# A change to a kernel

A Trainium2 kernel in Tile. Each change is traced through the code before it is run; then its result is given, and at the end why.

## The inputs

From the reference program:

~~~python
D_MODEL = 1024
BATCH = 1
SEQ = 2048
DEPTH = 1
MIX_WIDTH = D_MODEL
S5_WIDTH = D_MODEL // 4
S5_GROUP_DIM = 16
S5_GROUPS = S5_WIDTH // S5_GROUP_DIM
S5_STATE = 64
SSD_INNER = MIX_WIDTH - S5_WIDTH
SSD_HEAD_DIM = 64
SSD_HEADS = SSD_INNER // SSD_HEAD_DIM
SSD_GROUPS = 4
SSD_HPG = SSD_HEADS // SSD_GROUPS
SSD_STATE = 128
SSD_CONV = 4
SSD_CHUNK = 128
SSD_CONV_DIM = SSD_INNER + 2 * SSD_GROUPS * SSD_STATE
IN_COLS = S5_WIDTH + SSD_INNER + SSD_CONV_DIM + SSD_HEADS
MEM_LEN = 256
XA_HEADS = 4
XA_HEAD_DIM = D_MODEL // XA_HEADS
D_FF = 256 * ((8 * D_MODEL // 3 + 255) // 256)
FFN_CONV = 3
NORM_EPS = 1e-6
kernel_name = "hybrid_s5_ssd_xattn_convffn"
~~~

The reference program's inputs, by name, type and shape:

~~~text
x: float32 [1, 2048, 1024]
mem: float32 [1, 256, 1024]
mix_norm_w: float32 [1, 1024]
w_in: float32 [1, 1024, 2828]
s5_lambda_re: float32 [1, 16, 64]
s5_lambda_im: float32 [1, 16, 64]
s5_log_dt: float32 [1, 16]
s5_b_re: float32 [1, 16, 64, 16]
s5_b_im: float32 [1, 16, 64, 16]
s5_c_re: float32 [1, 16, 16, 64]
s5_c_im: float32 [1, 16, 16, 64]
s5_d: float32 [1, 256]
s5_w_glu: float32 [1, 256, 256]
ssd_conv_w: float32 [1, 4, 1792]
ssd_conv_b: float32 [1, 1792]
ssd_dt_bias: float32 [1, 12]
ssd_a_log: float32 [1, 12]
ssd_d: float32 [1, 12]
ssd_norm_w: float32 [1, 768]
w_out: float32 [1, 1024, 1024]
xa_norm_w: float32 [1, 1024]
mem_norm_w: float32 [1, 1024]
xa_wq: float32 [1, 1024, 1024]
xa_wk: float32 [1, 1024, 1024]
xa_wv: float32 [1, 1024, 1024]
xa_wo: float32 [1, 1024, 1024]
ffn_norm_w: float32 [1, 1024]
ffn_w_up: float32 [1, 1024, 5632]
ffn_conv_w: float32 [1, 3, 2816]
ffn_conv_b: float32 [1, 2816]
ffn_w_down: float32 [1, 2816, 1024]
final_norm_w: float32 [1024]
~~~

## The kernel

This version passes the check below. Parts that the changes do not touch are left out, as marked.

~~~python
from contextlib import ExitStack
import numpy as np
import concourse.bass as bass
import concourse.tile as tile
from concourse import mybir
from concourse.masks import make_identity
F32 = mybir.dt.float32
F32R = mybir.dt.float32r
I32 = mybir.dt.int32
AF = mybir.ActivationFunctionType
ALU = mybir.AluOpType
AX = mybir.AxisListType
P = 128
LOG2E = 1.4426950408889634
ROUND = 12582912.0
def flat(a):
    return a.rearrange("p a b -> p (a b)")
def bcol(a, n):
    return a.rearrange("p (a b) -> p a b", b=1).to_broadcast([a.shape[0], a.shape[1], n])
class Kit:
    def __init__(self, tc, cx, n_t, n_raw):
        self.tc, self.nc = tc, tc.nc
        self.V, self.S, self.G, self.TE = tc.nc.vector, tc.nc.scalar, tc.nc.gpsimd, tc.nc.tensor
        ep = cx.enter_context
        self.cp = ep(tc.tile_pool(name="const", bufs=1))
        self.dp = ep(tc.tile_pool(name="dram", bufs=1, space=bass.MemoryType.DRAM))
        self.rp = ep(tc.tile_pool(name="raw", bufs=n_raw))
        self.tp = ep(tc.tile_pool(name="t", bufs=n_t))
        self.pp = ep(tc.tile_pool(name="ps", bufs=8, space=bass.MemoryType.PSUM))
        self.sm = ep(tc.tile_pool(name="small", bufs=4))
        self.fg, self.bg = [], []
        nc = self.nc
        self.ident = self.cp.tile([P, P], F32, name="ident")
        make_identity(nc, self.ident)
        self.m05 = self.cp.tile([P, 1], F32, name="m05")
        nc.vector.memset(self.m05, -0.5)
    def raw(self, n=1024):
        return self.rp.tile([P, n], F32, tag="raw", name="raw")
    def t(self, dt=F32, n=512, p=P):
        return self.tp.tile([p, n], dt, tag="t", name="t")
    def ps(self):
        return self.pp.tile([P, 512], F32, tag="ps", name="ps")
    def step(self, n=1, m=1):
        for lst, k in ((self.fg, n), (self.bg, m)):
            for _ in range(k):
                while lst:
                    try:
                        next(lst[0])
                        break
                    except StopIteration:
                        lst.pop(0)
    def drain(self, bg=False):
        lst = self.bg if bg else self.fg
        while lst:
            try:
                next(lst[0])
            except StopIteration:
                lst.pop(0)
    def halves(self, src, hi, lo):
        self.S.activation(hi, src, AF.Copy)
        self.V.tensor_tensor(lo, src, hi.bitcast(F32), op=ALU.subtract)
    def split(self, src, n=512):
        hi, lo = self.t(F32R, n), self.t(F32R, n)
        self.halves(src, hi, lo)
        return hi, lo
    def split2(self, raw):
        return [self.split(raw[:, 0:512]), self.split(raw[:, 512:1024])]
    def load(self, src):
        raw = self.raw()
        self.nc.sync.dma_start(out=raw, in_=src)
        return raw
    def load2(self, src):
        return self.split2(self.load(src))
    def mm3(self, out, terms, first=True, last=True):
        n = len(terms)
        for i, (lh, ll, rh, rl) in enumerate(terms):
            self.TE.matmul(out, lh, rh, start=first and i == 0, stop=False)
            self.TE.matmul(out, lh, rl, start=False, stop=False)
            self.TE.matmul(out, ll, rh, start=False, stop=last and i == n - 1)
    def rstd(self, out, ss, scale, eps):
        n = out.shape[1]
        self.V.tensor_scalar(out, ss, scale, eps, op0=ALU.mult, op1=ALU.add)
        self.G.tensor_tensor(out, out, self.m05[:, 0:1].to_broadcast([P, n]), op=ALU.pow)
    def norm(self, x, xs, w):
        ss = self.sm.tile([P, 1], F32, tag="ss", name="ss")
        self.S.activation(xs, x, AF.Square, accum_out=ss)
        self.rstd(ss, ss, 1.0 / 1024, 1e-6)
        self.V.scalar_tensor_tensor(xs, x, ss[:, 0:1], w, op0=ALU.mult, op1=ALU.mult)
    def tr4(self, src, hf):
        p = self.ps()
        for q in range(4):
            c = (hf * 4 + q) * 128
            self.TE.transpose(p[:, q * 128:q * 128 + 128], src[:, c:c + 128], self.ident)
        return p
    def exp(self, pool, x, n, tag):
        V = self.V
        def t(nm, dt=F32):
            return pool.tile([P, n], dt, tag=f"{tag}{nm}", name=f"{tag}{nm}")
        r, kf, p, ki = t("r"), t("k"), t("p"), t("i", I32)
        V.tensor_scalar(r, x, -87.0, 88.0, op0=ALU.max, op1=ALU.min)
        V.tensor_scalar(kf, r, LOG2E, ROUND, op0=ALU.mult, op1=ALU.add)
        V.tensor_scalar(kf, kf, ROUND, None, op0=ALU.subtract)
# ... lines 103 to 105 left out
        V.tensor_tensor(p, p, r, op=ALU.mult)
        for c in (1 / 120., 1 / 24., 1 / 6., 0.5, 1.0):
            V.scalar_tensor_tensor(p, p, c, r, op0=ALU.add, op1=ALU.mult)
        V.tensor_scalar(kf, kf, 127.0, None, op0=ALU.add)
        V.tensor_copy(ki, kf)
        V.tensor_scalar(ki, ki, 23, None, op0=ALU.logical_shift_left)
        V.scalar_tensor_tensor(p, p, 1.0, ki.bitcast(F32), op0=ALU.add, op1=ALU.mult)
        return p
class MixerIn:
    def __init__(self, k, cx, a, dram, T):
        self.k, self.a, self.d, self.T, self.NB = k, a, dram, T, T // 512
        nc, tc, V, G = k.nc, k.tc, k.V, k.G
        ep = cx.enter_context
        def pool(nm, bufs):
# ... lines 120 to 125 stand in the diff
        self.cw = c([P, 14, 5], "cw")
        nc.sync.dma_start(out=self.cw, in_=a["ssd_cw"])
        V.tensor_scalar(self.cw, self.cw, 0.5, None, op0=ALU.mult)
        self.dtb = c([12, 1], "dtb")
        nc.sync.dma_start(out=self.dtb, in_=a["ssd_dtb"])
        self.D, self.nw = c([P, 6], "D"), c([P, 6], "nw")
        nc.sync.dma_start(out=self.D, in_=a["ssd_D"])
        nc.sync.dma_start(out=self.nw, in_=a["ssd_nw"])
        V.tensor_scalar(self.nw, self.nw, 0.5, None, op0=ALU.mult)
        al = c([P, 12], "al")
        G.dma_start(out=al, in_=a["ssd_alog"].partition_broadcast(P))
        self.na = c([P, 12], "na")
        V.tensor_scalar(self.na, k.exp(self.sp, al, 12, "ea"), -1.0, None, op0=ALU.mult)
        self.one = c([P, 1], "one")
        V.memset(self.one, 1.0)
        self.tri = c([P, P], "tri")
        V.memset(self.tri, 1.0)
        G.affine_select(out=self.tri, in_=self.tri, pattern=[[1, P]], compare_op=ALU.is_ge, fill=0.0, base=0, channel_multiplier=-1)
# ... lines 144 to 151 left out
        G.affine_select(out=self.last, in_=self.last, pattern=[[0, P]], compare_op=ALU.is_ge, fill=0.0, base=-127, channel_multiplier=1)
# ... lines 153 to 162 left out
        k.halves(wdr, self.wdh, self.wdl)
# ... lines 164 to 166 left out
        for q in self.pk:
            V.memset(q, 0.0)
        self.prev = [self.u() for i in range(2)]
        for q in self.prev:
            V.memset(q, 0.0)
    def u(self, n=384, dt=F32):
# ... lines 173 to 179 stand in the diff
    def norm1_direct(self):
        k = self.k
        hs = [(k.t(F32R), k.t(F32R)) for _ in range(8)]
        for t in range(4):
            xs = self.norm1(t)
            for hf in range(2):
                p = k.tr4(xs, hf)
                for q in range(4):
                    h, l = hs[hf * 4 + q]
                    s, pq = slice(t * 128, t * 128 + 128), p[:, q * 128:q * 128 + 128]
                    k.halves(pq, h[:, s], l[:, s])
        return hs
    def norm1_rest(self):
        k = self.k
        for t in range(4, self.T // 128):
            xs = self.norm1(t)
            yield
            yield
            ht = k.raw()
            for hf in range(2):
                k.S.activation(ht[:, hf * 512:hf * 512 + 512], k.tr4(xs, hf), AF.Copy)
# ... lines 201 to 211 stand in the diff
        self.fetch()
        p = k.ps()
        for part in range(2):
            h, l = w[part]
            k.mm3(p, [(h[:, q * 128:q * 128 + 128], l[:, q * 128:q * 128 + 128], *hs[part * 4 + q]) for q in range(4)], first=part == 0, last=part == 1)
            k.step()
        return p
    def fetch(self):
        if self.order:
            self.ahead.append(self.k.load2(self.a["w_in"][self.order.pop(0)]))
# ... lines 222 to 233 left out
        k.V.scalar_tensor_tensor(xc, th, 1.0, xc, op0=ALU.add, op1=ALU.mult)
        return xc
    def zgate(self, p, i):
# ... lines 237 to 239 left out
        z = self.zp.tile([P, 512], F32, tag=f"z{i}", name="z")
        k.V.scalar_tensor_tensor(z, th, 1.0, p, op0=ALU.add, op1=ALU.mult)
        return z
    def dtprep(self, hs, b):
        k, V, S, TE = self.k, self.k.V, self.k.S, self.k.TE
        p = k.ps()
        k.mm3(p[0:12, :], [(self.wdh[:, q * 12:q * 12 + 12], self.wdl[:, q * 12:q * 12 + 12], *hs[q]) for q in range(8)])
# ... lines 247 to 249 left out
        pt = k.ps()
        for c in range(4):
            TE.transpose(pt[:, c * 12:c * 12 + 12], df[:, c * 128:c * 128 + 128], k.ident[0:12, 0:12])
# ... lines 253 to 258 left out
        V.tensor_scalar(s, e, 2.0, None, op0=ALU.add)
        V.reciprocal(s, s)
        V.tensor_tensor(s, s, e, op=ALU.mult)
        V.tensor_tensor(s2, s, s, op=ALU.mult)
        V.tensor_scalar(q, s2, 1 / 15., 1 / 13., op0=ALU.mult, op1=ALU.add)
        V.tensor_tensor(q, q, s2, op=ALU.mult)
        for c in (1 / 11., 1 / 9., 1 / 7., 1 / 5., 1 / 3.):
            V.scalar_tensor_tensor(q, q, c, s2, op0=ALU.add, op1=ALU.mult)
        V.scalar_tensor_tensor(q, q, 1.0, s, op0=ALU.add, op1=ALU.mult)
        V.tensor_scalar(v, v, 0.0, None, op0=ALU.max)
        dt, da, acs, hr, nacs, E, cd = sm("dt"), sm("da"), sm("acs"), sm("hr", F32R), sm("nacs"), sm("E"), sm("cd")
        V.scalar_tensor_tensor(dt, q, 2.0, v, op0=ALU.mult, op1=ALU.add)
# ... lines 271 to 276 stand in the diff
        pk = self.pk[b % 2]
        V.tensor_copy(hr, acs)
        V.tensor_copy(pk[:, :, 0:12], r4(hr.bitcast(F32)))
        V.tensor_tensor(pk[:, :, 32:44], r4(acs), r4(hr.bitcast(F32)), op=ALU.subtract)
        yield
        pr = k.ps()
        for c in range(4):
            TE.transpose(pr[0:44, c * 128:c * 128 + 128], pk[:, c, :], k.ident)
        rows = k.t(F32R, p=44)
        S.activation(rows, pr[0:44, :], AF.Copy)
        V.tensor_scalar(nacs, acs, -1.0, None, op0=ALU.mult)
        S.activation(E, acs, AF.Exp)
        pc = k.ps()
        TE.matmul(pc[:, 0:48], self.last, acs, start=True, stop=True)
# ... lines 291 to 293 left out
    def ssd(self, b, pr, dd, xs, Bs, Cs, zs, sqacc):
        k, V, S, G, TE = self.k, self.k.V, self.k.S, self.k.G, self.k.TE
        r6 = lambda a: a.rearrange("p (a b) -> p a b", b=64)
        v6 = lambda a, c: bcol(a[:, c * 12 + pr * 6:c * 12 + pr * 6 + 6], 64)
        L = self.lp.tile([P, 4, 6, P], F32, tag="L", name="L")
        for hh in range(6):
            h = pr * 6 + hh
            p = k.ps()
            TE.matmul(p, self.sel[h], dd["rows"], start=True, stop=False)
# ... lines 303 to 309 stand in the diff
            cs = slice(c * 128, c * 128 + 128)
            px = k.ps()
            for i in range(3):
                TE.transpose(px[:, i * 128:i * 128 + 128], xs[i][:, cs], k.ident)
            xdt, xdd = self.u(), self.u()
            V.tensor_tensor(r6(xdt), r6(px[:, 0:384]), v6(dd["dt"], c), op=ALU.mult)
            V.tensor_tensor(r6(xdd), r6(xdt), L[:, c, :, 127:128].to_broadcast([P, 6, 64]), op=ALU.mult)
            pB = k.ps()
            for i in range(2):
                TE.transpose(pB[:, i * 128:i * 128 + 128], Bs[i][:, cs], k.ident)
            Bt = self.u(256)
            S.activation(Bt, pB[:, 0:256], AF.Copy)
            st[c] = [xdt, xdd, Bt]
        def stage_cb(c):
            cs = slice(c * 128, c * 128 + 128)
            pc = k.ps()
            for i in range(2):
                TE.matmul(pc[:, i * 128:i * 128 + 128], Bs[i][:, cs], Cs[i][:, cs], start=True, stop=True)
            M = [self.u() for _ in range(2)]
            for i in range(2):
                m3 = M[i].rearrange("p (h l) -> p h l", h=3)
                V.tensor_tensor(m3, L[:, c, i * 3:i * 3 + 3, :], pc[:, i * 128:i * 128 + 128].rearrange("p (h l) -> p h l", h=1).to_broadcast([P, 3, P]), op=ALU.mult)
            st[c].append(M)
        def stage_y(c):
            cs = slice(c * 128, c * 128 + 128)
            xdt, xdd, Bt, M = st[c]
            po = k.ps()
            for i in range(2):
                o = slice(i * 192, i * 192 + 192)
                TE.matmul(po[:, o], Cs[i][:, cs], self.prev[pr][:, o], start=True, stop=True)
            yo = self.u()
            V.tensor_tensor(r6(yo), r6(po[:, 0:384]), v6(dd["E"], c), op=ALU.mult)
            pS = k.ps()
            for i in range(2):
                o = slice(i * 192, i * 192 + 192)
                TE.matmul(pS[:, o], Bt[:, i * 128:i * 128 + 128], xdd[:, o], start=True, stop=True)
            np_ = self.u()
            V.tensor_tensor(r6(np_), r6(self.prev[pr]), v6(dd["cd"], c), op=ALU.mult)
            V.tensor_tensor(np_, pS[:, 0:384], np_, op=ALU.add)
            self.prev[pr] = np_
            pd = k.ps()
            for h in range(6):
                o = slice(h * 64, h * 64 + 64)
                TE.matmul(pd[:, o], M[h // 3][:, (h % 3) * 128:(h % 3) * 128 + 128], xdt[:, o], start=True, stop=True)
            V.tensor_tensor(yo, pd[:, 0:384], yo, op=ALU.add)
            st[c] = yo
        def stage_out(c):
            cs = slice(c * 128, c * 128 + 128)
            yo = st.pop(c)
            py = k.ps()
            for i in range(3):
                TE.transpose(py[:, i * 128:i * 128 + 128], yo[:, i * 128:i * 128 + 128], k.ident)
            for i in range(3):
                j = pr * 3 + i
                V.scalar_tensor_tensor(gt[i][:, cs], xs[i][:, cs], self.D[:, j:j + 1], py[:, i * 128:i * 128 + 128], op0=ALU.mult, op1=ALU.add)
                V.tensor_tensor(gt[i][:, cs], gt[i][:, cs], zs[j][:, cs], op=ALU.mult)
# ... lines 366 to 380 left out
        for i in range(3):
            j = pr * 3 + i
            if pr == 0 and i == 0:
                S.activation(sqacc, gt[i], AF.Square)
            else:
                sq = k.t()
                S.activation(sq, gt[i], AF.Square)
# ... lines 388 to 402 stand in the diff
        for pr in range(2):
            one += [2 + pr * 3 + i for i in range(3)] + [8 + pr * 3 + i for i in range(3)]
            for i in range(2):
                one += [14 + pr * 2 + i, 18 + pr * 2 + i]
        self.order, self.ahead = one * self.NB, []
        hs = self.norm1_direct()
        self.fetch()
        self.fetch()
# ... lines 411 to 418 stand in the diff
            for i in range(2):
                p = self.proj(hs, i)
                ut = k.t()
                k.S.activation(ut, p, AF.Copy)
                k.nc.scalar.dma_start(out=self.d["u"][i][:, b * 512:b * 512 + 512], in_=ut)
                next(dtp, None)
            for pr in range(2):
                if b == self.NB - 1 and pr == 1:
                    k.bg.append(last)
                for i in range(3):
                    zs[pr * 3 + i] = self.zgate(self.proj(hs, 2 + pr * 3 + i), pr * 3 + i)
                    next(dtp, None)
                xs = [self.conv(self.proj(hs, 8 + pr * 3 + i), pr * 3 + i) for i in range(3)]
# ... lines 432 to 437 stand in the diff
def s5_setup(k, a, d, up, NJ):
    nc, V, G, TE, S = k.nc, k.V, k.G, k.TE, k.S
    sp = d["s5p"]
    sm = lambda nm, dt=F32: sp.tile([P, 16], dt, tag="5" + nm, name=nm)
    def b16(x, n=16):
        return bcol(x, n)
# ... lines 444 to 446 left out
    G.dma_start(out=ld, in_=a["s5_ldt"].partition_broadcast(P))
# ... lines 448 to 454 left out
    x1, ph, kf = sm("x1"), sm("ph"), sm("kf")
    V.tensor_tensor(x1, lr, dt, op=ALU.mult)
    mag = k.exp(sp, x1, 16, "e2")
    V.tensor_tensor(ph, li, dt, op=ALU.mult)
    yield
    V.tensor_scalar(kf, ph, 0.6366197723675814, ROUND, op0=ALU.mult, op1=ALU.add)
    V.tensor_scalar(kf, kf, ROUND, None, op0=ALU.subtract)
# ... lines 462 to 465 left out
    V.tensor_scalar(k0, ki, 1, None, op0=ALU.bitwise_and)
    V.tensor_scalar(k1, ki, 2, None, op0=ALU.bitwise_and)
# ... lines 468 to 473 left out
    V.tensor_tensor(z, ph, ph, op=ALU.mult)
    V.tensor_scalar(s0, z, -1.9515295891e-4, 8.3321608736e-3, op0=ALU.mult, op1=ALU.add)
    V.tensor_tensor(s0, s0, z, op=ALU.mult)
    V.scalar_tensor_tensor(s0, s0, -1.6666654611e-1, z, op0=ALU.add, op1=ALU.mult)
    V.scalar_tensor_tensor(s0, s0, 1.0, ph, op0=ALU.add, op1=ALU.mult)
    V.tensor_scalar(c0, z, 2.443315711809948e-5, -1.388731625493765e-3, op0=ALU.mult, op1=ALU.add)
    V.tensor_tensor(c0, c0, z, op=ALU.mult)
    V.scalar_tensor_tensor(c0, c0, 4.166664568298827e-2, z, op0=ALU.add, op1=ALU.mult)
    V.scalar_tensor_tensor(c0, c0, -0.5, z, op0=ALU.add, op1=ALU.mult)
    V.tensor_scalar(c0, c0, 1.0, None, op0=ALU.add)
    sn, cs = sm("sn"), sm("cs")
    for out, p0, q0, op in ((sn, s0, c0, ALU.add), (cs, c0, s0, ALU.subtract)):
        V.tensor_tensor(out, p0, even, op=ALU.mult)
        V.tensor_tensor(t1, q0, odd, op=ALU.mult)
        V.tensor_tensor(out, out, t1, op=op)
        V.tensor_tensor(out, out, sg, op=ALU.mult)
# ... lines 490 to 493 left out
    V.tensor_tensor(Xr[:, :, 1], mag, cs, op=ALU.mult)
# ... lines 495 to 500 left out
        V.tensor_tensor(xr, br, ar, op=ALU.mult)
        V.tensor_tensor(t, bi, ai, op=ALU.mult)
        V.tensor_tensor(xr, xr, t, op=ALU.subtract)
        V.tensor_tensor(xi, br, ai, op=ALU.mult)
        V.tensor_tensor(t, bi, ar, op=ALU.mult)
        V.tensor_tensor(xi, xi, t, op=ALU.add)
# ... lines 507 to 514 left out
    V.tensor_tensor(den, lr, lr, op=ALU.mult)
    V.tensor_tensor(t1, li, li, op=ALU.mult)
    V.tensor_tensor(den, den, t1, op=ALU.add)
    V.reciprocal(den, den)
    ar, ai = Xr[:, :, 1], Xi[:, :, 1]
    V.tensor_scalar(a1, ar, 1.0, None, op0=ALU.subtract)
# ... lines 521 to 523 left out
        V.tensor_tensor(out, out, t1, op=op)
        V.tensor_tensor(out, out, den, op=ALU.mult)
    big = lambda nm: sp.tile([P, 16, 16], F32, tag="5" + nm, name=nm)
    b1, b2, Ca, Cb, Ba, Bb = (big(n) for n in ("b1", "b2", "Ca", "Cb", "Ba", "Bb"))
    t2 = up(256).rearrange("p (a b) -> p a b", a=16)
# ... lines 529 to 534 left out
    for out, p0, q0, op in ((Ba, b1, b2, ALU.add), (Bb, b2, b1, ALU.subtract)):
        V.tensor_tensor(out, p0, b16(fr), op=ALU.mult)
        V.tensor_tensor(t2, q0, b16(fi), op=ALU.mult)
        V.tensor_tensor(out, out, t2, op=op)
# ... lines 539 to 546 left out
        V.tensor_tensor(o4, m(A), n(X), op=ALU.mult)
        V.tensor_tensor(w4, m(B), n(Y), op=ALU.mult)
        V.tensor_tensor(o, o, w, op=op)
        return o
    def put(dst, src):
        G.dma_start(out=dst.rearrange("g p n -> p g n"), in_=src.rearrange("p (g n) -> p g n", g=4))
    for q in range(4):
        gs = slice(q * 4, q * 4 + 4)
# ... lines 555 to 560 left out
        p = k.ps()
        for i in range(4):
            g = q * 4 + i
            TE.matmul(p[0:16, i * 128:i * 128 + 16], Ba[:, g, :], Ca[:, g, :], start=True, stop=True)
            TE.matmul(p[0:16, i * 128 + 16:i * 128 + 128], Ba[:, g, :], C1[:, i * 128:i * 128 + 112], start=True, stop=True)
# ... lines 566 to 570 left out
        G.memset(Tt, 0.0)
# ... lines 572 to 579 left out
        for w in range(2):
# ... lines 581 to 585 left out
            p = k.ps()
            for i in range(4):
                TE.transpose(p[:, i * 128:i * 128 + 128], WT[:, i * 128:i * 128 + 128], k.ident)
# ... lines 589 to 593 left out
    V.tensor_tensor(r8, mag, mag, op=ALU.mult)
    V.tensor_tensor(r8, r8, r8, op=ALU.mult)
    V.tensor_tensor(r8, r8, r8, op=ALU.mult)
    nst = NJ.bit_length() - 1
    Er, Ei = (sp.tile([P, nst + 3, 16], F32, tag=n, name=n) for n in ("Er", "Ei"))
    V.tensor_copy(Er[:, 0, :], cs)
# ... lines 600 to 602 left out
        V.tensor_tensor(t1, e, f, op=ALU.mult)
        V.tensor_scalar(Ei[:, q + 1, :], t1, 2.0, None, op0=ALU.mult)
        V.tensor_tensor(t1, e, e, op=ALU.mult)
        V.tensor_tensor(u1, f, f, op=ALU.mult)
# ... lines 607 to 630 left out
def stage_s5(k, a, d, T):
    nc, V, S, G, TE = k.nc, k.V, k.S, k.G, k.TE
    NJ = T // 8
    JH = NJ // 128
    with ExitStack() as cx:
        bp = cx.enter_context(k.tc.tile_pool(name="s5big", bufs=12, reuse_waits="tile"))
        big = lambda: bp.tile([P, 1024], F32, tag="b", name="b")
# ... lines 638 to 641 left out
        for jh in range(JH):
# ... lines 643 to 647 left out
            for s in range(0, 8, 2):
# ... lines 649 to 652 left out
                pv = p.rearrange("p (s h g c) -> p s h g c", s=2, h=2, g=8)
                for gh in range(2):
                    o = ut[jh, gh].rearrange("p (g s c) -> p s g c", g=8, s=8)[:, s:s + 2]
                    if gh:
                        S.activation(o, pv[:, :, gh], AF.Copy)
                    else:
                        V.tensor_copy(o, pv[:, :, gh])
# ... lines 660 to 662 left out
        def load(g):
            tab, ww, cct = k.t(), k.t(n=256), k.t(n=384)
            nc.sync.dma_start(out=tab, in_=d["tab"][g].rearrange("p a b -> p (a b)"))
            nc.sync.dma_start(out=ww, in_=d["ww"][g])
            nc.sync.dma_start(out=cct, in_=d["cct"][g])
            kons[g] = (tab, ww, cct)
        def inp(g):
            p = k.ps()
            for jh in range(JH):
                TE.transpose(p[:, jh * 128:jh * 128 + 128], ut[jh, g // 8][:, (g % 8) * 128:(g % 8) * 128 + 128], k.ident)
            us[g] = k.t(n=NJ)
            S.activation(us[g], p[:, 0:NJ], AF.Copy)
        def state(g):
            tab, ww, _ = kons[g]
            p = k.ps()
            for q in range(2):
                TE.matmul(p[:, q * NJ:q * NJ + NJ], ww[:, q * 128:q * 128 + 128], us[g], start=True, stop=True)
# ... lines 680 to 684 left out
            G.memset(p3[:, :, 0:1], 0.0)
            V.tensor_tensor(p3[:, :, 1:NJ + 1], R.rearrange("p (a j) -> p a j", a=1).to_broadcast([P, 2, NJ]), tab.rearrange("p (a j) -> p a j", a=2), op=ALU.mult)
            vs[g] = p3
        def outp(g):
            _, _, cct = kons.pop(g)
            p3, ug = vs.pop(g), us.pop(g)
            if g % 8 == 0:
                for jh in range(JH):
                    yt[jh, g // 8] = big()
            p = k.ps()
            for jh in range(JH):
                js, o = slice(jh * 128, jh * 128 + 128), p[:, jh * 128:jh * 128 + 128]
                TE.matmul(o, ug[:, js], cct[:, 256:384], start=True, stop=False)
                TE.matmul(o, p3[:, 0, js], cct[:, 0:128], start=False, stop=False)
                TE.matmul(o, p3[:, 1, js], cct[:, 128:256], start=False, stop=True)
# ... lines 700 to 703 left out
        def fin(i):
            for jh in range(JH):
                for b in range(2):
                    gf[i, jh * 2 + b] = k.t()
                for t4 in range(2):
                    p = k.ps()
                    for q in range(4):
                        t = t4 * 4 + q
                        TE.transpose(p[:, q * 128:q * 128 + 128], yt[jh, i][:, t * 128:t * 128 + 128], k.ident)
# ... lines 713 to 716 left out
        load(0)
        load(1)
# ... lines 719 to 723 left out
        for g in range(16):
            if g + 2 < 16:
                load(g + 2)
# ... lines 727 to 736 left out
        for b in range(T // 512):
            gs = [k.split(gf[i, b]) for i in range(2)]
            for o in range(2):
                p = k.ps()
                k.mm3(p, [(wgh[:, q * 256 + o * 128:q * 256 + o * 128 + 128], wgl[:, q * 256 + o * 128:q * 256 + o * 128 + 128], *gs[q]) for q in range(2)])
# ... lines 742 to 744 left out
                G.dma_start(out=d["yT"][b * 4:b * 4 + 4, :, o, :].rearrange("c p n -> p c n"), in_=th.rearrange("p (c n) -> p c n", c=4))
                yield
class Memory:
    def __init__(self, k, a, d):
        self.k, self.a, self.d = k, a, d
    def prep(self):
        k, nc = self.k, self.k.nc
        mw = k.raw()
        k.G.dma_start(out=mw, in_=self.a["mem_norm_w"].partition_broadcast(P))
        self.m = [(k.t(F32R), k.t(F32R)) for _ in range(4)]
        for t in range(2):
            x = k.load(self.a["mem"][t * 128:t * 128 + 128, :])
            xs = k.raw()
            k.norm(x, xs, mw)
            yield
            yield
            for hf in range(2):
                p = k.tr4(xs, hf)
                for q in range(2):
                    h, l = (v.rearrange("p (a m) -> p a m", a=2)[:, :, t * 128:t * 128 + 128] for v in self.m[hf * 2 + q])
                    k.halves(p[:, q * 256:q * 256 + 256].rearrange("p (a m) -> p a m", a=2), h, l)
                yield
    def proj(self, name, n=1):
        k = self.k
        out = [(k.t(F32R), k.t(F32R)) for _ in range(4)]
        for dt in range(8):
            w = k.load2(self.a[name][dt])
            p = k.ps()
            o = p[:, 0:256]
            for part in range(2):
                h, l = w[part]
                terms = []
                for q in range(4):
                    mh, ml = self.m[part * 2 + q // 2]
                    s = slice((q % 2) * 256, (q % 2) * 256 + 256)
                    terms.append((h[:, q * 128:q * 128 + 128], l[:, q * 128:q * 128 + 128], mh[:, s], ml[:, s]))
                k.mm3(o, terms, first=part == 0, last=part == 1)
                k.step(n)
            s = slice((dt % 2) * 256, (dt % 2) * 256 + 256)
            k.halves(o, out[dt // 2][0][:, s], out[dt // 2][1][:, s])
        return out
    def scores(self, K, n=1):
        k = self.k
        for h in range(4):
            W = [k.load2(self.a["wqT"][2 * h + q]) for q in range(2)]
            kh, kl = K[h]
            for f2 in range(4):
                p = k.ps()
                for q in range(2):
                    ft = f2 * 2 + q
                    terms = []
                    for e in range(2):
                        wh, wl = W[e][ft // 4]
                        ws, ks = slice((ft % 4) * 128, (ft % 4) * 128 + 128), slice(e * 256, e * 256 + 256)
                        terms.append((wh[:, ws], wl[:, ws], kh[:, ks], kl[:, ks]))
                    k.mm3(p[:, q * 256:q * 256 + 256], terms)
                go = k.t()
                k.S.activation(go, p, AF.Copy)
                k.nc.scalar.dma_start(out=self.d["G"][f2 * 2:f2 * 2 + 2, :, h * 256:h * 256 + 256].rearrange("a p n -> p a n"), in_=go.rearrange("p (a n) -> p a n", a=2))
                k.step(n)
    def values(self, Vt, n=1):
        k = self.k
        for h in range(4):
            W = [k.load2(self.a["wo"][2 * h + q]) for q in range(2)]
            vh, vl = Vt[h]
            for mt in range(2):
                for nh in range(2):
                    p = k.ps()
                    terms = []
                    for e in range(2):
                        s = slice(e * 256 + mt * 128, e * 256 + mt * 128 + 128)
                        terms.append((vh[:, s], vl[:, s], *W[e][nh]))
                    k.mm3(p, terms)
                    vo = k.t()
# ... lines 819 to 825 stand in the diff
    bp = ep(tc.tile_pool(name="bB", bufs=9, reuse_waits="tile"))
    t2p = ep(tc.tile_pool(name="bT", bufs=10, reuse_waits="tile"))
    big = lambda: bp.tile([P, 1024], F32, tag="b", name="b")
    r2 = lambda: t2p.tile([P, 512], F32R, tag="t2", name="t2")
    gp = ep(tc.tile_pool(name="bG", bufs=8, reuse_waits="tile"))
    xaw, ffw = big(), big()
    G.dma_start(out=xaw, in_=a["xa_norm_w"].partition_broadcast(P))
    G.dma_start(out=ffw, in_=a["ffn_norm_w"].partition_broadcast(P))
    def loadw(src):
        return [k.load2(src[kt]) for kt in range(8)]
    def evac(src):
        out = []
        for hf in range(2):
            p = k.tr4(src, hf)
            h, l = r2(), r2()
            k.halves(p, h, l)
            out.append((h, l))
        return out
    def proj(act, W, nh, kts):
        p = k.ps()
        terms = []
        for kt in kts:
            h, l = act[kt // 4]
            s = slice((kt % 4) * 128, (kt % 4) * 128 + 128)
# ... lines 850 to 890 stand in the diff
        ss, rs = (k.sm.tile([P, 1], F32, tag=n, name=n) for n in ("sq", "rq"))
        S.activation(xs, x, AF.Square, accum_out=ss)
        k.rstd(rs, ss, 256.0 / 1024, 256.0 * 1e-6)
        V.tensor_tensor(xs, x, xaw, op=ALU.mult)
        st[t] = [x, rs, evac(xs)]
    def scores(t, mid=None):
        x, rs, act = st[t]
        pe = big()
        mx, su = (k.sm.tile([P, 4], F32, tag=n, name=n) for n in ("mx", "su"))
        for nh in range(2):
            if nh and mid:
                mid()
            p = proj(act, Gw, nh, range(8))
            m2, s2 = mx[:, 2 * nh:2 * nh + 2], su[:, 2 * nh:2 * nh + 2]
            V.tensor_reduce(m2, p.rearrange("p (a b) -> p a b", a=2), axis=AX.X, op=ALU.max)
            V.tensor_scalar(m2, m2, rs[:, 0:1], -1.0, op0=ALU.mult, op1=ALU.mult)
            for j in range(2):
                h = 2 * nh + j
                S.activation(pe[:, h * 256:h * 256 + 256], p[:, j * 256:j * 256 + 256], AF.Exp, bias=mx[:, h:h + 1], scale=rs[:, 0:1], accum_out=su[:, h:h + 1])
            V.reciprocal(s2, s2)
            for j in range(2):
                h = 2 * nh + j
                V.tensor_scalar(pe[:, h * 256:h * 256 + 256], pe[:, h * 256:h * 256 + 256], su[:, h:h + 1], None, op0=ALU.mult)
        st[t] = [x, pe]
    def turn(t):
        st[t][1] = evac(st[t][1])
    def pv(t, mid=None):
        x, act = st[t]
        for nh in range(2):
            if nh and mid:
                mid()
            s = slice(nh * 512, nh * 512 + 512)
            V.tensor_tensor(x[:, s], proj(act, Vw, nh, range(8)), x[:, s], op=ALU.add)
        G.dma_start(out=d["x2"][t * 128:t * 128 + 128, :], in_=x)
        xs = k.raw()
        k.norm(x, xs, ffw)
        st[t] = [xs]
    def h3(t):
        xs, = st.pop(t)
        ht = big()
        for hf in range(2):
# ... lines 932 to 938 stand in the diff
    for t in range(NT):
        if t + 1 < NT:
            scores(t + 1, lambda: turn(t))
        else:
# ... lines 943 to 956 stand in the diff
    nc.sync.dma_start(out=cw, in_=a["ffn_cw"])
    fw = xp.tile([P, 1024], F32, tag="x", name="fw")
# ... lines 959 to 968 stand in the diff
                    r0 = b * BT + t * 128
                    nc.sync.dma_start(out=acc[t], in_=d["x2"][r0:r0 + 128, :])
# ... lines 971 to 983 stand in the diff
            for s in range(2):
                for h in range(NH):
                    p = ps[s][h] = k.ps()
                    terms = []
                    for kt in range(8):
                        wh, wl = wu[s][kt // 4]
                        c = slice((kt % 4) * 128, (kt % 4) * 128 + 128)
                        terms.append((wh[:, c], wl[:, c], *hs[kt][h]))
                    k.mm3(p, terms)
# ... lines 993 to 998 stand in the diff
                V.tensor_scalar(c, gb[h][:, 2:514], cw[:, i, 2:3], cw[:, i, 3:4], op0=ALU.mult, op1=ALU.add)
                for q in (1, 0):
# ... lines 1001 to 1018 stand in the diff
            S.activation(xs, acc[t], AF.Square, accum_out=ss)
# ... lines 1020 to 1029 stand in the diff
        d = dict(h1T=D([T // 512, P, 4096], "h1T"), G=D([8, P, 1024], "Gd"), VW=D([8, P, 1024], "VWd"), u=D([2, P, T], "ud"),
                 yT=D([T // 128, P, 8, 128], "yTd"), x1=D([T, 1024], "x1d"), x2=D([T, 1024], "x2d"), h3T=D([T // 1024, 8, P, 1024], "h3Td"),
                 tab=D([16, P, 2, NJ], "tabd"), ww=D([16, P, 256], "wwd"), cct=D([16, P, 384], "cctd"),
                 rs=k.cp.tile([P, T // 128], F32, name="rs"), r8=k.cp.tile([P, 16], F32, name="r8"))
        mem = Memory(k, a, d)
        with ExitStack() as c2:
            d["s5p"] = c2.enter_context(tc.tile_pool(name="s5p", bufs=1))
            mix = MixerIn(k, c2, a, d, T)
            k.bg.append(s5_setup(k, a, d, mix.u, NJ))
            mix.run(mem.prep())
# ... lines 1040 to 1054 stand in the diff
    cat = np.concatenate
    tiles = lambda w: w.reshape(8, 128, -1, 128).transpose(2, 1, 0, 3).reshape(-1, 128, 1024)
    rows = lambda w: w.reshape(-1, 128, 1024)
    w, wu = z("w_in"), z("ffn_w_up")
    bre, bim, cre, cim = z("s5_b_re").transpose(1, 0, 2), z("s5_b_im").transpose(1, 0, 2), z("s5_c_re").transpose(2, 0, 1), z("s5_c_im").transpose(2, 0, 1)
    o = dict(
# ... lines 1061 to 1063 left out
        wk=tiles(z("xa_wk")), wv=tiles(z("xa_wv")), wqT=rows(z("xa_wq").T), wo=rows(z("xa_wo")), w_out=rows(z("w_out")),
        w_up=wu.reshape(8, 128, 2, 22, 128).transpose(3, 2, 1, 0, 4).reshape(22, 2, 128, 1024), w_down=rows(z("ffn_w_down")),
        ffn_cw=cat([z("ffn_conv_w"), a["ffn_conv_b"]]).reshape(4, 22, 128).transpose(2, 1, 0),
        ssd_cw=cat([z("ssd_conv_w"), a["ssd_conv_b"]]).reshape(5, 14, 128).transpose(2, 1, 0),
        ssd_dtb=z("ssd_dt_bias")[:, None], ssd_alog=z("ssd_a_log"), ssd_D=np.repeat(z("ssd_d"), 64).reshape(6, 128).T, ssd_nw=z("ssd_norm_w").reshape(6, 128).T,
        s5_lre=cat([z("s5_lambda_re").T] * 2), s5_lim=cat([z("s5_lambda_im").T] * 2), s5_ldt=z("s5_log_dt"),
        s5_b1=cat([bre, bim]), s5_b2=cat([bim, bre]), s5_c1=cat([cre, cim]), s5_c2=cat([cim, cre]), s5_dT=z("s5_d").reshape(16, 16).T,
        w_glu=z("s5_w_glu").reshape(2, 128, 256).transpose(1, 0, 2).reshape(128, 512))
    return {n: np.ascontiguousarray(v) for n, v in o.items()}
def kernel(**inputs):
# ... lines 1074 to 1076 left out
    T = a["x"].shape[0]
# ... lines 1078 to 1080 left out
    out = nc.dram_tensor("out", (T, 1024), F32, kind="ExternalOutput").ap()
    with tile.TileContext(nc) as tc:
        trunk(tc, aps, out, T)
    r = _run(nc, [arrays], core_ids=[0])
    return r.results[0]["out"].reshape(1, T, 1024)
~~~

## The check

Each version is built for the chip and then run in the instruction-level simulator with its race detector on. The run must end, and the outputs must be finite and agree with the reference within bounds. A version can fail by a data race, a semaphore race, a deadlock, NaN or inf, wrong values, a read of memory that it has not written, or a refusal by the build. The simulator fills memory that was never written with NaN and refuses most reads of bytes that still belong to an earlier tile. Tile gives a tile its slot at its first write; tiles of one tag take their slots in the order in which the code first writes them, while other ready work may be reordered; a deadlock over slots is found when the kernel is built. The race detector takes semaphore waits and drains, with what follows from them, as order. Queue order serves between TensorE's matmuls and transposes, except in the row-tile case below; on another engine it does not order a compute instruction's write after an earlier compute instruction's read, whatever the distance. It also counts as data races, when nothing orders them, two engines on one PSUM bank and 32-partition quadrant, reads included; two matmuls from different row tiles of one tiling mode into one bank and quadrant; and two Pool instructions in which different Q7 cores both read or both write the same 16 partitions, the cores being counted from each operand's start partition. A wait on an engine's compute instruction covers its earlier compute instructions. Most reads of SBUF or PSUM bytes last written under another tensor's name are refused, padding included.

## Change 1, to the kernel above

~~~diff
--- before.py
+++ after.py
@@ -120,6 +120,10 @@
             return ep(tc.tile_pool(name="a" + nm, bufs=bufs, reuse_waits="tile"))
         self.cp, self.up, self.zp, self.sp, self.lp = pool("C", 1), pool("U", 15), pool("Z", 1), pool("S", 2), pool("L", 1)
         cp = self.cp
+        x3 = flat(self.lp.tile([P, 4, 6, P], F32, tag="L", name="L").rearrange("p c h l -> p c (h l)"))
+        self.x0 = [x3[:, 0:1024], x3[:, 1024:2048], x3[:, 2048:3072], k.raw()]
+        for t in range(4):
+            nc.sync.dma_start(out=self.x0[t], in_=a["x"][t * 128:t * 128 + 128, :])
         c = lambda shape, nm, dt=F32: cp.tile(shape, dt, name=nm)
         self.xw = k.raw()
         G.dma_start(out=self.xw, in_=a["mix_norm_w"].partition_broadcast(P))
@@ -173,7 +177,7 @@
         return self.up.tile([P, n], dt, tag="u", name="u")
     def norm1(self, t):
         k = self.k
-        x = k.load(self.a["x"][t * 128:t * 128 + 128, :])
+        x = self.x0[t] if t < 4 else k.load(self.a["x"][t * 128:t * 128 + 128, :])
         xs = k.raw()
         k.norm(x, xs, self.xw)
         return xs
@@ -201,11 +205,8 @@
                 yield
             b, o = divmod(t * 128, 512)
             k.nc.scalar.dma_start(out=self.d["h1T"][b].rearrange("p (a n) -> p a n", a=8)[:, :, o:o + 128], in_=ht.rearrange("p (a n) -> p a n", a=8))
-    def load_h(self, b):
-        hs = []
-        for c in range(4):
-            hs += self.k.load2(self.d["h1T"][b][:, c * 1024:c * 1024 + 1024])
-        return hs
+    def fetch_h(self, b, cs):
+        return [self.k.load(self.d["h1T"][b][:, c * 1024:c * 1024 + 1024]) for c in cs]
     def proj(self, hs, i):
         k = self.k
         w = self.ahead.pop(0)
@@ -271,6 +272,8 @@
         r4 = lambda a: a.rearrange("p (a b) -> p a b", b=12)
         V.tensor_tensor(r4(da), r4(dt), self.na.rearrange("p (a b) -> p a b", a=1).to_broadcast([P, 4, 12]), op=ALU.mult)
         yield
+        yield
+        yield
         pa = k.ps()
         TE.matmul(pa[:, 0:48], self.tri, da, start=True, stop=True)
         V.tensor_copy(acs, pa[:, 0:48])
@@ -303,7 +306,8 @@
             TE.matmul(p, self.idr, self.mask, start=False, stop=True)
             for c in range(4):
                 S.activation(L[:, c, hh, :], p[:, c * 128:c * 128 + 128], AF.Exp, bias=dd["nacs"][:, c * 12 + h:c * 12 + h + 1])
-            yield
+            if hh % 2:
+                yield
         gt = [k.t() for _ in range(3)]
         st = {}
         def stage_in(c):
@@ -388,15 +392,18 @@
                 V.tensor_tensor(sqacc, sqacc, sq, op=ALU.add)
             S.activation(gt[i], gt[i], AF.Copy, scale=self.nw[:, j:j + 1])
             k.nc.scalar.dma_start(out=self.d["yT"][b * 4:b * 4 + 4, :, 2 + j, :].rearrange("c p n -> p c n"), in_=gt[i].rearrange("p (c n) -> p c n", c=4))
-            yield
+        yield
         if pr == 1:
-            for _ in range(4):
-                yield
-            pq = k.ps()
-            for c in range(4):
-                TE.matmul(pq[:, c:c + 1], sqacc[:, c * 128:c * 128 + 128], self.one, start=True, stop=True)
-            k.rstd(self.d["rs"][:, b * 4:b * 4 + 4], pq[:, 0:4], 0.25 / 768, 1e-6)
-            yield
+            k.bg.insert(0, self.ssq(b, sqacc))
+    def ssq(self, b, sqacc):
+        k = self.k
+        yield
+        yield
+        pq = k.ps()
+        for c in range(4):
+            k.TE.matmul(pq[:, c:c + 1], sqacc[:, c * 128:c * 128 + 128], self.one, start=True, stop=True)
+        k.rstd(self.d["rs"][:, b * 4:b * 4 + 4], pq[:, 0:4], 0.25 / 768, 1e-6)
+        yield
     def run(self, last):
         k = self.k
         one = [0, 1]
@@ -411,8 +418,10 @@
         k.bg.insert(0, self.norm1_rest())
         for b in range(self.NB):
             if b:
-                hs = self.load_h(b)
-            sqacc = self.zp.tile([P, 512], F32, tag="sqa", name="sqa")
+                hs = [pair for raw in hraw for pair in k.split2(raw)]
+                hs += [pair for raw in self.fetch_h(b, (2, 3)) for pair in k.split2(raw)]
+                k.step(4)
+            sqacc = self.zp.tile([P, 512], F32, tag="sqa", name="sqa", bufs=2)
             zs = [None] * 6
             dtp = self.dtprep(hs, b)
             next(dtp)
@@ -432,6 +441,8 @@
                 Bs, Cs = [], []
                 for i in range(2):
                     Bs.append(self.conv(self.proj(hs, 14 + pr * 2 + i), 6 + pr * 2 + i))
+                    if pr == 1 and i == 1 and b + 1 < self.NB:
+                        hraw = self.fetch_h(b + 1, (0, 1))
                     Cs.append(self.conv(self.proj(hs, 18 + pr * 2 + i), 10 + pr * 2 + i))
                 k.drain()
                 k.fg.append(self.ssd(b, pr, self.dd, xs, Bs, Cs, zs, sqacc))
@@ -819,7 +830,7 @@
                     k.S.activation(vo, p, AF.Copy)
                     k.nc.scalar.dma_start(out=self.d["VW"][2 * h + mt][:, nh * 512:nh * 512 + 512], in_=vo)
                     k.step(n)
-def stage_b(k, cx, a, d, T, BT=1024):
+def stage_b(k, cx, a, d, T, early, BT=1024):
     nc, tc, V, S, G = k.nc, k.tc, k.V, k.S, k.G
     NT = T // 128
     ep = cx.enter_context
@@ -850,41 +861,8 @@
             terms.append((h[:, s], l[:, s], *W[kt][nh]))
         k.mm3(p, terms)
         return p
-    W = loadw(a["w_out"])
-    ys = {}
-    def yprep(t):
-        raw = k.load(d["yT"][t].rearrange("p a b -> p (a b)"))
-        act = []
-        for hf in range(2):
-            h, l = r2(), r2()
-            k.halves(raw[:, hf * 512:hf * 512 + 512], h, l)
-            act.append((h, l))
-        x = big()
-        nc.sync.dma_start(out=x, in_=a["x"][t * 128:t * 128 + 128, :])
-        ys[t] = (act, x)
-    yprep(0)
-    yprep(1)
+    st = {}
     Gw = []
-    for t in range(NT):
-        if t + 2 < NT:
-            yprep(t + 2)
-        act, x = ys.pop(t)
-        for nh in range(2):
-            s = slice(nh * 512, nh * 512 + 512)
-            p2 = proj(act, W, nh, range(2, 8))
-            p1 = proj(act, W, nh, [0, 1])
-            V.scalar_tensor_tensor(x[:, s], p2, d["rs"][:, t:t + 1], x[:, s], op0=ALU.mult, op1=ALU.add)
-            V.scalar_tensor_tensor(x[:, s], p1, 0.5, x[:, s], op0=ALU.mult, op1=ALU.add)
-        G.dma_start(out=d["x1"][t * 128:t * 128 + 128, :], in_=x)
-        if t >= NT - 8:
-            kt = t - (NT - 8)
-            raw, pair = k.load(d["G"][kt]), []
-            for nh in range(2):
-                h, l = (gp.tile([P, 512], F32R, tag="g", name="g") if kt >= 6 else k.t(F32R) for _ in range(2))
-                k.halves(raw[:, nh * 512:nh * 512 + 512], h, l)
-                pair.append((h, l))
-            Gw.append(pair)
-    st = {}
     def prep(t):
         x, xs = big(), k.raw()
         nc.sync.dma_start(out=x, in_=d["x1"][t * 128:t * 128 + 128, :])
@@ -932,7 +910,41 @@
             S.activation(ht[:, hf * 512:hf * 512 + 512], k.tr4(xs, hf), AF.Copy)
         b, o = divmod(t * 128, BT)
         nc.scalar.dma_start(out=d["h3T"][b].rearrange("kt p n -> p kt n")[:, :, o:o + 128], in_=ht.rearrange("p (a n) -> p a n", a=8))
-    prep(0)
+    W = loadw(a["w_out"])
+    ys = {}
+    def yprep(t):
+        raw = k.load(d["yT"][t].rearrange("p a b -> p (a b)"))
+        act = []
+        for hf in range(2):
+            h, l = r2(), r2()
+            k.halves(raw[:, hf * 512:hf * 512 + 512], h, l)
+            act.append((h, l))
+        x = big()
+        nc.sync.dma_start(out=x, in_=a["x"][t * 128:t * 128 + 128, :])
+        ys[t] = (act, x)
+    yprep(0)
+    yprep(1)
+    for t in range(NT):
+        if t + 2 < NT:
+            yprep(t + 2)
+        act, x = ys.pop(t)
+        for nh in range(2):
+            s = slice(nh * 512, nh * 512 + 512)
+            p2 = proj(act, W, nh, range(2, 8))
+            p1 = proj(act, W, nh, [0, 1])
+            V.scalar_tensor_tensor(x[:, s], p2, d["rs"][:, t:t + 1], x[:, s], op0=ALU.mult, op1=ALU.add)
+            V.scalar_tensor_tensor(x[:, s], p1, 0.5, x[:, s], op0=ALU.mult, op1=ALU.add)
+        G.dma_start(out=d["x1"][t * 128:t * 128 + 128, :], in_=x)
+        if t == NT - 2:
+            prep(0)
+        if t >= NT - 8:
+            kt = t - (NT - 8)
+            raw, pair = k.load(d["G"][kt]), []
+            for nh in range(2):
+                h, l = (gp.tile([P, 512], F32R, tag="g", name="g") if kt in (5, 6) else k.t(F32R) for _ in range(2))
+                k.halves(raw[:, nh * 512:nh * 512 + 512], h, l)
+                pair.append((h, l))
+            Gw.append(pair)
     scores(0)
     Vw = loadw(d["VW"])
     prep(1)
@@ -943,14 +955,30 @@
             turn(t)
         if t >= 1:
             h3(t - 1)
-        pv(t, (lambda: prep(t + 2)) if t + 2 < NT else None)
-    h3(NT - 1)
-def stage_c(k, cx, a, d, out, T, NF=22, BT=1024, GR=2):
+        if t == NT - 1:
+            early.send(None)
+        pv(t, (lambda: prep(t + 2)) if t + 2 < NT else (lambda: early.send(None)) if t == NT - 1 else None)
+    return lambda: h3(NT - 1)
+class Early:
+    def __init__(self, k, a, d):
+        self.load = lambda kt: k.load2(d["h3T"][0, kt])
+        self.wu = lambda s: k.load2(a["w_up"][0, s])
+        self.got, self.n = [], 0
+    def send(self, _):
+        self.n += 1
+        if self.n == 1:
+            self.w = [self.wu(s) for s in range(2)]
+            self.got += [self.load(kt) for kt in range(2)]
+        elif self.n == 2:
+            self.got += [self.load(kt) for kt in range(2, 5)]
+        else:
+            self.got += [self.load(kt) for kt in range(5, 8)]
+def stage_c(k, cx, a, d, out, T, first, tail, NF=22, BT=1024, GR=2):
     nc, tc, V, S, G = k.nc, k.tc, k.V, k.S, k.G
-    NH, NT = BT // 512, BT // 128
+    NH, NT, NB = BT // 512, BT // 128, T // BT
     ep = cx.enter_context
     xp = ep(tc.tile_pool(name="cX", bufs=NT + 1, reuse_waits="tile"))
-    t2p = ep(tc.tile_pool(name="cT", bufs=12, reuse_waits="tile"))
+    t2p = ep(tc.tile_pool(name="cT", bufs=18, reuse_waits="tile"))
     cp = ep(tc.tile_pool(name="cC", bufs=1, reuse_waits="tile"))
     t2 = lambda n=512, dt=F32: t2p.tile([P, n], dt, tag="t2", name="t2")
     cw = cp.tile([P, NF, 4], F32, name="cw")
@@ -959,10 +987,12 @@
     G.dma_start(out=fw, in_=a["final_norm_w"].partition_broadcast(P))
     halo = cp.tile([P, NF, 2], F32, name="halo")
     V.memset(halo, 0.0)
-    for b in range(T // BT):
-        hs = [k.load2(d["h3T"][b, kt]) for kt in range(8)]
+    first.send(None)
+    hs, wu = first.got, first.w
+    for b in range(NB):
         acc = [None] * NT
-        def down(grp):
+        def down(ids, acts):
+            wd = [k.load2(a["w_down"][i]) for i in ids]
             for t in range(NT):
                 if acc[t] is None:
                     acc[t] = xp.tile([P, 1024], F32, tag="x", name="acc")
@@ -971,13 +1001,11 @@
                 s = slice((t % 4) * 128, (t % 4) * 128 + 128)
                 for nh in range(2):
                     p = k.ps()
-                    k.mm3(p, [(ah[t // 4][0][:, s], ah[t // 4][1][:, s], *wd[nh]) for ah, wd in grp])
+                    k.mm3(p, [(ah[t // 4][0][:, s], ah[t // 4][1][:, s], *w[nh]) for ah, w in zip(acts, wd)])
                     o = acc[t][:, nh * 512:nh * 512 + 512]
                     V.tensor_tensor(o, p, o, op=ALU.add)
-        pend, cur = None, []
+        pend, ids, acts = [], [], []
         for i in range(NF):
-            wu = [k.load2(a["w_up"][i, s]) for s in range(2)]
-            wd = k.load2(a["w_down"][i])
             ps = [[None] * NH for _ in range(2)]
             gb = [t2(514) for _ in range(NH)]
             act = []
@@ -993,6 +1021,11 @@
                     if s == 0:
                         G.tensor_copy(gb[h][:, 0:2], halo[:, i, :] if h == 0 else gb[h - 1][:, 512:514])
                         S.activation(gb[h][:, 2:514], p, AF.Copy)
+            if tail:
+                tail()
+                tail = None
+            if i + 1 < NF:
+                wu = [k.load2(a["w_up"][i + 1, s]) for s in range(2)]
             G.tensor_copy(halo[:, i, :], gb[NH - 1][:, 512:514])
             for h in range(NH):
                 c = t2()
@@ -1001,18 +1034,22 @@
                     V.scalar_tensor_tensor(c, gb[h][:, q:q + 512], cw[:, i, q:q + 1], c, op0=ALU.mult, op1=ALU.add)
                 S.activation(c, c, AF.Silu)
                 V.tensor_tensor(c, c, ps[1][h], op=ALU.mult)
-                ah, al = k.t(F32R), k.t(F32R)
+                ah, al = t2(dt=F32R), t2(dt=F32R)
                 k.halves(c, ah, al)
                 act.append((ah, al))
-            cur.append((act, wd))
+            ids.append(i)
+            acts.append(act)
             if pend:
-                down(pend)
-                pend = None
-            if len(cur) == GR:
-                pend, cur = cur, []
-        for grp in (pend, cur):
-            if grp:
-                down(grp)
+                down(*pend)
+                pend = []
+            if len(ids) == GR:
+                pend, ids, acts = (ids, acts), [], []
+        if b + 1 < NB:
+            hs = [k.load2(d["h3T"][b + 1, kt]) for kt in range(8)]
+            wu = [k.load2(a["w_up"][0, s]) for s in range(2)]
+        for grp in (pend, (ids, acts)):
+            if grp and grp[0]:
+                down(*grp)
         for t in range(NT):
             xs = k.raw()
             ss = k.sm.tile([P, 1], F32, tag="ss", name="ss")
@@ -1020,10 +1057,10 @@
             k.rstd(ss, ss, 1.0 / 1024, 1e-6)
             V.scalar_tensor_tensor(xs, acc[t], ss[:, 0:1], fw, op0=ALU.mult, op1=ALU.mult)
             r0 = b * BT + t * 128
-            nc.sync.dma_start(out=out[r0:r0 + 128, :], in_=xs)
+            G.dma_start(out=out[r0:r0 + 128, :], in_=xs)
 def trunk(tc, a, out, T):
     with ExitStack() as cx:
-        k = Kit(tc, cx, 58, 4)
+        k = Kit(tc, cx, 53, 6)
         nc = k.nc
         D = lambda shape, nm: k.dp.tile(shape, F32, name=nm)
         NJ = T // 8
@@ -1040,15 +1077,18 @@
             k.drain(bg=True)
             K = mem.proj("wk")
             k.drain()
+            k.drain(bg=True)
         k.fg.append(stage_s5(k, a, d, T))
         Vt = mem.proj("wv", 2)
         mem.scores(K, 2)
         mem.values(Vt, 2)
         k.drain()
         with ExitStack() as c2:
-            stage_b(k, c2, a, d, T)
+            first = Early(k, a, d)
+            tail = stage_b(k, c2, a, d, T, first)
+            tail()
         with ExitStack() as c2:
-            stage_c(k, c2, a, d, out, T)
+            stage_c(k, c2, a, d, out, T, first, None)
 def layout(inp):
     a = {n: np.asarray(v) for n, v in inp.items()}
     z = lambda n: a[n][0]
~~~

### Trace

1. Hunks in order.
 - MixerIn init: the single "L" slot (12,288 B) and one raw tile receive four loads of `a["x"]`, kept as `self.x0`.
 - `norm1` uses `x0[t]` for t < 4. `load_h` becomes `fetch_h`, which returns raw tiles.
 - `dtprep` gains two yields; `ssd` yields on odd hh only.
 - The end of `ssd` hands its sum of squares to a new generator `ssq` on `k.bg`; `sqa` gets bufs=2.
 - `run` fetches raws 0 and 1 of the next block early.
 - `stage_b` takes `early`. The projection loop moves below the helpers, `prep(0)` moves to t == NT - 2, and `gp` now holds kt 5 and 6 instead of 6 and 7.
 - `Early` loads h3T and w_up tiles (tags "raw" and "t").
 - `stage_c`: cT 12 to 18, w_up prefetch, w_down loaded inside `down`, output DMA from Pool.
 - `trunk`: `Kit(tc, cx, 58, 4)` becomes `Kit(tc, cx, 53, 6)`, with one more drain of bg.

2. x0. `lp` has bufs=1 and tag "L", and the tile has 4*6*128 = 3072 columns. The rearrangement gives p c (h l), `flat` gives [P, 3072], and the slices 0:1024, 1024:2048 and 2048:3072 fit exactly. Does a later `L` overwrite x0 too early? `ssd` first writes its own L tile after `norm1_direct` has read x0, and Tile makes that first write wait for the release of the earlier tile. Each slice is written by a DMA under that same tile before `k.norm` reads it. Closed by `x = self.x0[t] if t < 4 else ...`.

3. `ssq`. It reads sqacc after `ssd` is done. For b = 0 it may run while block 1 has begun; `bufs=2` gives block 1 another slot. For the last block it is inserted during `k.drain()` after `K = mem.proj("wk")`, and the added `k.drain(bg=True)` runs it inside the `with` that owns the pools. `rs` is written before stage_b reads it. VectorE reads `pq` from PSUM in `rstd`, while the Pool `pow` touches only `out`, in SBUF. Legal.

4. Raws. With 6 slots, `fetch_h(b + 1, (0, 1))` holds two until `k.split2(raw)`. Those two plus `xw` and a pair of working raws make five. Raws of `norm1_rest` come and go. No cycle shows here.

5. Space in stage C, in bytes:
 - raw 6*4096 = 24,576
 - t 53*2060 (conv's `k.t(n=515)`), rounded to 2080 each = 110,240
 - cX 9*4096 = 36,864
 - cT 18*2056, rounded to 2080 each = 37,440
 - cC 352+192 = 544
 - const about 672
 - small about 640

 The sum is 210,976. The Trainium skill's page on SBUF gives about 208 KiB usable (212,992), so it fits by about 2 KB. In the mixer the change is -10,400 + 8,192 + 2,048 = -160. Stage B falls by about 2 KiB. No refusal by space follows.

6. Tag "t" in stage_b, where the pool has shrunk to 53 slots. `loadw` is `[k.load2(src[kt]) for kt in range(8)]`. Each `load2` makes two `split` calls, and each `split` makes two `k.t` tiles, so four tiles per kt and 32 per weight. W takes 32. At t = NT-8 .. NT-1 (8..15), Gw takes four tiles per kt, from `gp` only when `kt in (5, 6)`. After kt 0..4, t holds 32 + 20 = 52 of 53. kt 5 and 6 take all 8 slots of `gp`. kt 7, at t = 15, comes after the last `proj(act, W, ...)` in the code, so W's slots come free and kt 7 gets its four. Does this phase close? Yes: 52 is at most 53, and kt 7 waits only on matmuls placed before it.

7. After that phase, W is dead and Gw holds kt 0..4 and 7 in t, which is 6*4 = 24 tiles. Then `scores(0)` and `Vw = loadw(d["VW"])` ask for 32 more. Can Vw fit beside Gw? 53 - 24 = 29 slots remain. kt 0..6 of Vw use 28, and the hi tile of kt 7's first half takes the 29th. The lo tile of that half and both tiles of the second half have no slot. In the earlier version 24 + 32 = 56 fitted in 58.

8. Who could release a t slot?
 - Gw is read by `p = proj(act, Gw, nh, range(8))` in every `scores`. The last call is `scores(t + 1, ...)` at t = 14, for tile 15, so all 24 stay live until then.
 - Vw is read by `proj(act, Vw, nh, range(8))` in every `pv`, from `pv(0)` to `pv(15)`. `pv(0)` with nh = 0 reads both hi and lo of `Vw[7][0]`, and lo is one of the tiles without a slot.
 - No other tile of tag "t" lives at this point: `evac` uses `r2`, x and pe use `big`, xs uses `k.raw`. The tiles of Memory and stage_s5 have had their last readers.

9. Could the scheduler run `scores(1)` to `scores(15)` first and so free Gw? Each `prep` takes an x from `big`, and `pv(t)` is the last to read it. `bB` has 9 slots, two of them for `xaw` and `ffw`, so at most 7 remain for x, pe and ht. Fifteen or more x tiles would have to be live before `pv(0)`. Tiles of one tag are also first written in code order, and `prep(t + 2)` comes inside `pv(t)`. So `scores(15)` waits on `pv(0)`, `pv(0)` waits on `Vw[7]`, and `Vw[7]` waits on a Gw slot that only `scores(15)` frees. The cycle is closed.

10. Does partial freeing break it? `Gw[kt][0]` and `Gw[kt][1]` both have readers in tile 15's scores, nh = 0 and nh = 1, so no Gw tile ends early. A Vw tile in slot 1 to 29 is read until `pv(15)`. Three tiles stay short.

11. `Early`, briefly. The first `send` comes at t = 15, after Gw's last use: 32 for Vw plus 16 is 48. The second comes between the halves of `pv(15)`, when the 16 Vw tiles of nh = 0 end. The third comes in `stage_c`, when Vw is done. By then `h3T[0]` covers tiles 0..7, written by `h3` long before, so its loads have a writer.

12. `stage_c`, briefly. hs 32, wu 8, next wu 8 and wd 8 would be 56, but the next wu comes after the last matmul with the current one, so 48 are live at a time. In cT, an iteration takes gb 2, c 2 and act 4. With GR = 2, the acts of two groups are at most 16, but `down(*pend)` runs after the first iteration of the next group, so 8 + 4 are live plus gb and c, which 18 covers. `hs` of block 1 is loaded after the last up matmuls. No second fault appears.

13. Weighing. The riskier-looking accesses in the mixer are ordered by tile releases. The shortage in stage_b does not depend on timing: 24 + 32 = 56 tiles must be live at once in 53 slots. It is expected that slot allocation finds this cycle when the kernel is built, before any value is computed. The forecast is a deadlock.

Verdict before the run: it deadlocks (chance of passing: 4 in 100).

### Result

The version deadlocked.

~~~text
DeadlockException: Deadlock detected!
Tile t_11509 (needed by I-11511, InstTensorTensor from kernel.py::61) is waiting for a slot of tag 't' (without tag= or offset=, a tile's tag is its name) of pool 't' (bufs=53); all of that tag's slots are held by t_10805, t_10806, t_10809, t_10810, t_10884, t_10885, t_10888, t_10889, t_10963, t_10964, t_10967, t_10968, t_11042, t_11043, t_11046, t_11047, t_11121, t_11122, t_11125, t_11126, t_11361, t_11362, t_11365, t_11366, t_11438, t_11439, t_11442, t_11443, t_11448, t_11449, t_11452, t_11453, t_11458, t_11459, t_11462, t_11463, t_11468, t_11469, t_11472, t_11473, t_11478, t_11479, t_11482, [cut]
If the tiles on a line above must be live at the same time, raise bufs= for their tag or give some of them another tag.
  line 1122, in kernel: with tile.TileContext(nc) as tc:
~~~

## Trying a fix

Steps 7 to 9 found this: in the message, cut before its end, `t_11509` is the lo tile that step 7 leaves without a slot; the 20 holders up to `t_11126` are Gw kt 0 to 4, `t_11361` to `t_11366` kt 7, and Vw begins at `t_11438`.

~~~diff
--- before.py
+++ after.py
@@ -836,8 +836,8 @@
     ep = cx.enter_context
     bp = ep(tc.tile_pool(name="bB", bufs=9, reuse_waits="tile"))
-    t2p = ep(tc.tile_pool(name="bT", bufs=10, reuse_waits="tile"))
+    t2p = ep(tc.tile_pool(name="bT", bufs=8, reuse_waits="tile"))
     big = lambda: bp.tile([P, 1024], F32, tag="b", name="b")
     r2 = lambda: t2p.tile([P, 512], F32R, tag="t2", name="t2")
-    gp = ep(tc.tile_pool(name="bG", bufs=8, reuse_waits="tile"))
+    gp = ep(tc.tile_pool(name="bG", bufs=11, reuse_waits="tile"))
     xaw, ffw = big(), big()
     G.dma_start(out=xaw, in_=a["xa_norm_w"].partition_broadcast(P))
@@ -942,5 +942,5 @@
             raw, pair = k.load(d["G"][kt]), []
             for nh in range(2):
-                h, l = (gp.tile([P, 512], F32R, tag="g", name="g") if kt in (5, 6) else k.t(F32R) for _ in range(2))
+                h, l = (gp.tile([P, 512], F32R, tag="g", name="g") if 17 <= kt * 4 + nh * 2 + q < 28 else k.t(F32R) for q in range(2))
                 k.halves(raw[:, nh * 512:nh * 512 + 512], h, l)
                 pair.append((h, l))
~~~

Eleven Gw tiles go to `bG`, leaving 21 in t; with Vw's 32 that is exactly 53. Three more `bG` slots and two fewer in `bT` put stage B at 211,904 bytes, 160 below its total before the change. The new risk is `bT`: two acts of four tiles are live at once, so 8 suffice, and later `yprep` calls wait on matmuls that do not need them. A race or a later deadlock hidden so far remains possible. Chance of passing: 80 in 100.

The patched version passed the check.

The run confirms that the patch cures the fault for the check; it was not run on a chip. By the about 208 KiB of step 5, `bT` needs the cut to 8 beside eleven `bG` slots: neither 10 slots (216,000 in all) nor 9 (213,952) would fit, and neither was run.

The cut gives up an overlap: two low or high tiles fewer of `yprep(t + 2)` can be made before the matmuls of tile t have read theirs.

## Why change 1 failed

A tile waits while every slot of its tag is held, and the build refuses a cycle that such a wait closes; the message shows that rule at work. The tiles of two resident weight sets under one tag must fit together when the last reader of the first cannot run until the whole of the second has been read, as `scores(15)` here cannot run before `pv(0)`.

Before the change, `Kit(tc, cx, 58, 4)` had slots for the 56 tiles of both sets that stood under tag "t", with two to spare; the other eight tiles of Gw stood in `bG`.

On a chip. The build stops while the instructions are being ordered, so no program exists and nothing reaches a chip.

The trace in hindsight. The forecast was right, and by the real cause: step 7 decided it, and steps 8 to 10 closed the ways out.

Step 3 has one false detail: the Pool `pow` "touches only `out`"; it also reads `self.m05`, which is in SBUF too, so its finding stands. Its placing of the last `ssq` "during `k.drain()`" rests on yields of `ssd` in left-out lines.

The space sum of 210,976 B in step 5 recounts correctly. The failing version stopped in the build, so its data order was not run; the patched version leaves the lines of steps 2 to 4, 11 and 12 as they were, and it passed.

To carry over. When a change lowers the `bufs` of a shared tag, add up for each later phase the tiles of that tag that must be live together, two resident weight sets included, and check whether the last reader of the first set must wait, through data or through slots of another tag, for a reader of the second.
